# A change to a kernel

A Trainium2 kernel in raw Bass. Each change is traced through the code before it is run; then its result is given, and at the end why.

## The inputs

From the reference program:

~~~python
D_MODEL = 1024
BATCH = 1
SEQ = 256
DEPTH = 1
DN_HEADS = 4
DN_HEAD_DIM = 128
DN_WIDTH = DN_HEADS * DN_HEAD_DIM
DN_CONV = 4
DN_CHUNK = 64
MB_HEADS = 8
MB_HEAD_DIM = 64
MB_WIDTH = MB_HEADS * MB_HEAD_DIM
MB_BLOCK = 256
MB_TOPK = 3
MB_QCHUNK = 32
N_BRANCH = 2
IN_COLS = 4 * DN_WIDTH + 2 * DN_HEADS + 4 * MB_WIDTH + N_BRANCH * D_MODEL
NORM_EPS = 1e-6
LRU_W = 256
LRU_BLOCKS = 4
LRU_BLOCK_W = LRU_W // LRU_BLOCKS
LRU_C = 8.0
CONV_W = 4
MLSTM_HEADS = 4
MLSTM_HEAD_DIM = 64
MLSTM_W = MLSTM_HEADS * MLSTM_HEAD_DIM
MLSTM_CHUNK = 64
SB_HEADS = 4
SB_HEAD_DIM = 64
SB_W = SB_HEADS * SB_HEAD_DIM
SB_BLOCK = 128
FF = ((8 * D_MODEL // 3 + 255) // 256) * 256
EPS = 1e-6
SPLIT_SIZES = (LRU_W, LRU_W, 2 * MLSTM_W, MLSTM_W, MLSTM_W, MLSTM_HEADS, MLSTM_HEADS,
               SB_W, SB_W, SB_W, D_MODEL, D_MODEL, D_MODEL)
IN_COLS_2 = sum(SPLIT_SIZES)
GRID_W = 64
N_MEM = 256
HEAD_DIM = 64
NA_HEADS = 6
NA_WIDTH = NA_HEADS * HEAD_DIM
NA_WIN_ROWS = 8
NA_WIN_COLS = 16
def setup_inputs(seed=0):
    out = dict(first_inputs(seed))
    for name, value in second_inputs(seed + 1).items():
        if name != "x":
            out[name + "_2"] = value
    for name, value in third_inputs(seed + 2).items():
        if name != "x":
            out[name + "_3"] = value
    return out
def setup_inputs(seed=0):
    import zlib
    import numpy as np
    out = dict(_drawn_inputs(seed))
    spreads = {}
    factors = {'g_pre': 3.109,
     'g_post': 3.6,
     'dn_norm_g': 3.835,
     'norm_mix_g_2': 2.998,
     'lru_ba_2': 8.0,
     'lru_bx_2': 8.0,
     'mlstm_ig_b_2': 31.297,
     'norm_mix_g_3': 3.825,
     'norm_mem_g_3': 26.001,
     'na_rpb_3': 35.48,
     'rw_mu_w_3': 33.098,
     'rw_w2_3': 8.598,
     'rw_a0_3': 3.324,
     'rw_k_k_3': 43.4,
     'rw_k_a_3': 4.801,
     'rw_ln_g_3': 45.096,
     'rw_ln_b_3': 43.984,
     'norm_ffn_g_3': 23.167,
     'norm_final_g_3': 8.112,
     'norm_ffn_g_2': 5.696}
    for name, (base, spread) in spreads.items():
        noise = np.random.default_rng([zlib.crc32(name.encode()), seed]).standard_normal(out[name].shape)
        drawn = base * np.exp(spread * noise) if base else spread * noise
        out[name] = jnp.asarray(drawn.astype(out[name].dtype))
    for name, factor in factors.items():
        out[name] = (out[name] * factor).astype(out[name].dtype)
    return out
~~~

## The kernel

This version passes the check below. Parts that the changes do not touch are left out, as marked.

~~~python
from collections import Counter
from contextlib import ExitStack
import concourse.bass as bass
from concourse import mybir
import numpy as np
F32 = mybir.dt.float32
ALU = mybir.AluOpType
ACT = mybir.ActivationFunctionType
AX_X = mybir.AxisListType.X
P = 128
S = 256
TT = S // P
D = 1024
DC = D // P
BANK = 512
TILE = 512
RING = 6
SLOT = DC * TILE
PAD = 4
# ... lines 20 to 27 left out
FF = ((8 * D // 3 + 255) // 256) * 256
FFC = FF // P
NA_H, RW_H, MEM_H, HD = 6, 6, 4, 64
RW_W = RW_H * HD
RW_M = RW_H * 2 * TT
GRID = 64
NA_ROWS, NA_COLS = 8, 16
EXP, CAP, EFF = 16, 2 * S // 16, 2 * D
# ... lines 36 to 99 left out
        self.engine, self.sem, self.n = engine, sem, 0
# ... lines 101 to 111 left out
        self.ring = sb("ring", RING * SLOT)
        self.chan = sb("chan", 20, CHW)
        self.tok = sb("tok", TT * 3840)
        self.xs = sb("xs", TT, D)
        self.small = sb("small", TT, 16)
        self.x = sb("x", TT, D)
        self.xn = sb("xn", TT, D)
        self.hT = sb("hT", DC, S)
# ... lines 120 to 127 left out
        self.ps = ctx.enter_context(nc.psum_tensor("ps", [P, 8, BANK], F32))
        def sem(name):
            return ctx.enter_context(nc.semaphore(name))
        self.sem = sem
# ... lines 132 to 134 left out
        self.w_landed = [sem(f"w_landed{u}") for u in range(RING)]
        self.tile_done = [sem(f"tile_done{u}") for u in range(RING)]
        self.psum_free = [sem(f"psum_free{u}") for u in range(2)]
# ... lines 138 to 140 left out
        self.products = sem("products")
        self.vectors = sem("vectors")
# ... lines 143 to 145 left out
        self.count = {"products": 0, "vectors": 0, "activations": 0, "pools": 0, "loads": 0}
# ... lines 147 to 150 left out
    def tokens(self, width):
        return self.tok[:, 0:TT * width].rearrange("p (t n) -> p t n", t=TT)
# ... lines 153 to 160 left out
    def const(self, name):
        at, n = self.places[name]
        return self.constants[:, at:at + n]
# ... lines 164 to 166 left out
    def starts(self):
        return self.count["products"], self.count["vectors"], self.count["activations"]
    def advance(self, **steps):
        for name, n in steps.items():
            self.count[name] += n
# ... lines 172 to 184 left out
    for slot, before, dst, src in loads:
        sp.wait_ge(k.tile_done[slot], before + 1)
        sp.dma_start(dst, src).then_inc(k.w_landed[slot], 16)
def each_tile(engine, n, first_slot, body, skip=0):
    if n // 2 > skip // 2:
        with engine.Fori(skip // 2, n // 2) as i:
            for u in range(2):
                body(i, u, (first_slot + u) % 2)
    if n % 2 and skip < n:
        body(n // 2, 0, first_slot)
# ... lines 195 to 197 left out
        for part in parts:
# ... lines 199 to 207 left out
        for part in parts:
            part["skip"] = min(early, part["tiles"])
            assert part["skip"] in (0, 2, part["tiles"])
            early -= part["skip"]
    def tile(self, part, n, slot):
        dst = self.k.ring[:, slot * SLOT:(slot + 1) * SLOT].rearrange("p (c n) -> p c n", n=TILE)
        return dst[:, 0:self.chunks, 0:part["width"]], part["w"](n)
    def ahead(self):
        loads = []
        for part in self.parts:
# ... lines 218 to 221 left out
def project(k, hT, stream, narrow=None, vector=None, between=None, sync=None, gpsimd=None, ahead=()):
    nc = k.nc
    chunks = stream.chunks
    p0, v0, a0 = k.starts()
# ... lines 226 to 233 left out
    with nc.Block() as block:
        @block.sync
        def _(sp):
            if sync:
                sync(sp)
            for n, part in enumerate(stream.parts):
                beside(n, "sync", sp)
                def load(i, u, slot):
                    dst, src = stream.tile(part, 2 * i + u, slot)
                    sp.wait_ge(k.tile_done[slot], i + (part["start"][slot] + 1))
                    sp.dma_start(dst, src).then_inc(k.w_landed[slot], 16)
# ... lines 245 to 247 left out
        def _(pe):
            for index, part in enumerate(stream.parts):
                if narrow and index == 1:
                    w, out, n, landed = narrow
# ... lines 252 to 259 left out
                src = part.get("src", hT)
                def multiply(i, u, slot):
                    wt = k.ring[:, slot * SLOT:(slot + 1) * SLOT].rearrange("p (c n) -> p c n", n=TILE)
                    pe.wait_ge(k.w_landed[slot], i * 16 + 16 * (part["start"][slot] + 1))
                    pe.wait_ge(k.psum_free[slot], i + (part["copied"][slot] + 1))
                    if part["channel_major"]:
                        for n in range(width // P):
                            for c in range(chunks):
                                last = nc.tensor.matmul(k.ps[:, 2 * slot + n // 2, (n % 2) * S:(n % 2 + 1) * S],
                                                        wt[:, c, n * P:(n + 1) * P], src[:, c, 0:S],
                                                        start=c == 0, stop=c == chunks - 1)
                    else:
                        for t in range(TT):
                            for c in range(chunks):
                                last = nc.tensor.matmul(k.ps[:, 2 * slot + t, 0:width], src[:, c, t * P:(t + 1) * P],
                                                        wt[:, c, 0:width], start=c == 0, stop=c == chunks - 1)
                    last.then_inc(k.tile_done[slot], 1)
# ... lines 277 to 286 left out
                def copy(i, u, slot):
                    act.wait_ge(k.tile_done[slot], i + (part["start"][slot] + 2))
                    for b, n in copies(part):
                        last = nc.scalar.activation(part["out"](2 * i + u, b), shaped(k.ps[:, 2 * slot + b, 0:n], part),
                                                    part.get("func", ACT.Copy), scale=part.get("scale", 1.0))
                    last.then_inc(k.psum_free[slot], 1)
# ... lines 293 to 302 left out
    k.advance(products=1 if narrow else 0, activations=1 if narrow else 0)
def wait_copied(k, dve, part):
    first, n = part["first_slot"], part["tiles"]
    for slot, m in ((first, (n + 1) // 2), (1 - first, n // 2)):
# ... lines 307 to 311 left out
    def tile(n):
        return w[0, :, bass.ds(n * width + first, width)].rearrange("(c p) n -> p c n", p=P)
# ... lines 314 to 326 left out
def tok_part(k, w, col, width, tiles, rows, at, func=ACT.Copy):
    return {"w": columns(w, col, width), "width": width, "tiles": tiles, "channel_major": False,
            "out": to_tok(k, rows, at, width), "func": func}
def gate_part(k, w, col, tiles, gate, chunk=0):
# ... lines 331 to 343 left out
        for half in range(2):
# ... lines 345 to 348 left out
        self.rows = k.xs
        self.mixed = k.xn[:, :, :].rearrange("p t n -> p (t n)").rearrange("p (c s) -> p c s", s=S)
        self.before = self.STEPS if earlier else Counter()
# ... lines 352 to 355 left out
        self.turned, self.hT_act, self.hT_dve = (m.turned, m.hT_act, m.hT_dve) if m else [k.sem(f"{name}_{what}") for what in ("turned", "hT_act", "hT_dve")]
# ... lines 357 to 377 left out
                    last = nc.tensor.matmul(k.ps[:, i % 4, n * S:(n + 1) * S], w[:, c, (2 * p + n) * P:(2 * p + n + 1) * P], br["rows"](c),
                                            start=c == 0, stop=c == br["chunks"] - 1)
# ... lines 380 to 382 left out
                last.then_inc(k.tile_done[br["slot"]], 1)
def merge_branches(k, dve, m):
    nc = k.nc
    for p in range(DC // 2):
        pair = slice(2 * p, 2 * p + 2)
        for b, br in enumerate(m.branches):
# ... lines 389 to 394 left out
                dve.wait_ge(k.tile_done[br["slot"]], br["before"] + 2)
            sums = k.ps[:, i % 4, :].rearrange("p (c s) -> p c s", s=S)
            gate = br["gate"][:, pair, :]
# ... lines 398 to 410 left out
    slot, before = m.out[c // 4]
# ... lines 412 to 422 left out
        last = k.nc.tensor.transpose(k.ps[:, 4 + 2 * t + c // 4, c % 4 * P:(c % 4 + 1) * P], m.rows[:, t, c * P:(c + 1) * P], k.const("ident"))
# ... lines 424 to 428 left out
        last = k.nc.scalar.activation(k.hT[:, c, t * P:(t + 1) * P], k.ps[:, 4 + 2 * t, c * P:(c + 1) * P], ACT.Copy, scale=gain(c))
# ... lines 430 to 433 left out
        last = k.nc.vector.tensor_scalar(k.hT[:, c, t * P:(t + 1) * P], k.ps[:, 5 + 2 * t, (c - DC // 2) * P:(c - DC // 2 + 1) * P], gain(c), None, ALU.mult)
# ... lines 435 to 437 left out
        self.sums, self.half, self.root, self.rstd = [k.stat[:, 8 * n:8 * n + 8] for n in range(4)]
# ... lines 439 to 442 left out
def first_merge(k, m, tiles, ahead):
    nc = k.nc
    st = MergeStats(k)
    gate, gain = k.tok[:, 1536:1536 + D], k.tok[:, 2560:2560 + D]
# ... lines 447 to 459 left out
            issue(k, sp, [tile["load"] for tile in tiles])
# ... lines 461 to 484 left out
                pe.wait_ge(k.w_landed[tile["slot"]], 16 * (tile["before"] + 1))
# ... lines 486 to 494 left out
            project_rows(mixed_tile, 2, 1, range(DC)).then_inc(k.tile_done[mixed_tile["slot"]], 1)
            project_rows(narrow_tile, 3, 1, range(DC)).then_inc(k.tile_done[narrow_tile["slot"]], 1)
# ... lines 497 to 544 left out
                    act.wait_ge(k.tile_done[mixed_tile["slot"]], mixed_tile["before"] + 2)
# ... lines 546 to 549 left out
                    act.wait_ge(k.tile_done[narrow_tile["slot"]], narrow_tile["before"] + 2)
# ... lines 551 to 605 left out
def convolve(k, dve, first, chunks, weights, dst):
    nc = k.nc
    for tap in range(4):
        for c in range(chunks):
            src = k.chan[:, first + c, PAD - 3 + tap:PAD - 3 + tap + S]
# ... lines 611 to 616 left out
class GateFill:
# ... lines 618 to 622 left out
        for w, gate in tiles:
# ... lines 624 to 630 left out
        for i, (slot, before, gate) in enumerate(self.tiles):
# ... lines 632 to 645 left out
    def copy(self, k, act, unit):
        slot, before, gate = self.tiles[unit // 2]
        if unit % 2 == 0:
            act.wait_ge(self.done, unit // 2 + 1)
        else:
            act.wait_ge(k.tile_done[slot], before + 2)
        pair = slice(unit % 2 * 2, unit % 2 * 2 + 2)
        k.nc.scalar.activation(gate[:, pair, :], k.ps[:, unit % 4, :].rearrange("p (c s) -> p c s", s=S), ACT.Sigmoid).then_inc(self.read, 1)
# ... lines 654 to 662 left out
        before = 4 * (n - 1)
# ... lines 664 to 673 left out
    before = 4 * 5
# ... lines 675 to 685 left out
def invert_vector(k, dve, A_t, A21_t, X, Y, U, whole, whole_done):
# ... lines 687 to 690 left out
    def sums(bank, at=0):
        return k.ps[:, bank, at:at + 256].rearrange("p (m n) -> p m n", m=4)
    for n in range(1, 6):
        before = 4 * (n - 1)
# ... lines 695 to 701 left out
    before = 4 * 5
# ... lines 703 to 724 left out
    for half in range(2):
# ... lines 726 to 745 left out
def head(k, x, ahead):
    nc = k.nc
    early, late = parameter_loads(k)
    rstd, sums = k.stat[:, 0:TT], k.stat[:, TT:2 * TT]
    rows = k.tok[:, 0:2 * D]
    cw = condition(k)
    turned_bank = (4, 5, 7, 0)
    p0, v0, a0 = k.starts()
# ... lines 754 to 777 left out
            nc.tensor.transpose(k.ps[:, 6, P:2 * P], k.param_rows[:, 0, :], k.const("ident")).then_inc(k.products, 1)
# ... lines 779 to 792 left out
                        last = nc.tensor.transpose(chunk(c)[:, t * P:(t + 1) * P], k.xn[:, t, c * P:(c + 1) * P], k.const("ident"))
# ... lines 794 to 848 left out
    k.advance(pools=1, products=DC // 2 + 2, vectors=2 + TT + MOD_TILES // 2, activations=2 + MOD_TILES // 2)
# ... lines 850 to 855 left out
        self.tok = self.take(2 * TT * 512)
# ... lines 857 to 863 left out
        self.beta, self.g, self.g_neg, self.G, self.eG, self.eGr, self.t1, self.t2 = [k.stat[:, 8 * n:8 * n + 8] for n in range(8)]
        self.ea, self.G_neg = k.stat[:, 64:68], k.stat[:, 72:80]
def delta_inputs(k, s, parts):
# ... lines 867 to 872 left out
    p0, v0, a0 = k.starts()
    p0, a0 = p0 + 1, a0 + 1
# ... lines 875 to 884 left out
    post_gate_landed, post_gate_done = [k.sem(f"post_gate_{what}") for what in ("landed", "done")]
    def sync(sp):
        for dst, src in late:
# ... lines 888 to 913 left out
        nc.vector.tensor_tensor(diag, over(k.const("ident"), 8), along(s.G, P), ALU.mult).then_inc(k.vectors, 1)
# ... lines 915 to 962 left out
        nc.tensor.transpose(k.ps[:, 5, 0:P], k.param_rows[:, 1, :], k.const("ident"))
# ... lines 964 to 972 left out
        def copy(act):
            act.wait_ge(post_gate_done, n + 1)
            nc.scalar.copy(post_gate_rows(k)[:, n * TILE:(n + 1) * TILE], k.ps[:, 6 + n, :])
# ... lines 976 to 991 left out
                nc.tensor.transpose(k.ps[:, 4 + t, h * P:(h + 1) * P], qkv[:, 4 + h, t * P:(t + 1) * P], k.const("ident"))
                last = nc.tensor.transpose(k.ps[:, 6 + t, h * P:(h + 1) * P], qkv[:, 8 + h, t * P:(t + 1) * P], k.const("ident"))
# ... lines 994 to 1017 left out
def delta_and_attention(k, s, fill, qT, kT, v, scale, mask, gate, out, yT, ahead):
# ... lines 1019 to 1032 left out
    half = MB_H // 2
# ... lines 1034 to 1042 left out
    def sums(u):
# ... lines 1044 to 1052 left out
    turned, copied, mixed, finished = [k.sem(f"moba_{what}") for what in ("turned", "copied", "mixed", "finished")]
    y_turned, zeroed = k.sem("first_y_turned"), k.sem("delta_zeroed")
    with nc.Block() as block:
# ... lines 1056 to 1063 left out
        def _(pe):
            more = fill.products(k, pe)
# ... lines 1066 to 1069 left out
                last = nc.tensor.transpose(k.ps[:, 4 + n // 4, (n % 4) * P:(n % 4 + 1) * P], A(n), k.const("ident"))
# ... lines 1071 to 1139 left out
                        last = nc.tensor.transpose(k.ps[:, bank + c // 2, c % 2 * S + t * P:c % 2 * S + (t + 1) * P], src[:, t, c * P:(c + 1) * P], k.const("ident"))
# ... lines 1141 to 1241 left out
        def _(act):
# ... lines 1243 to 1245 left out
            def copy(u):
                act.wait_ge(turned, u + 1)
                n = keys(u) // P * half * P
                b = turned_bank[u]
                nc.scalar.copy(probs_t[u], k.ps[:, b:b + n // BANK, :].rearrange("p b n -> p (b n)")).then_inc(copied, 1)
# ... lines 1251 to 1256 left out
            nc.scalar.activation(s.t1, s.t1, ACT.Sqrt, bias=k.const("eps"), scale=1.0 / DN_D).then_inc(out_root, 1)
# ... lines 1258 to 1273 left out
def first_layer(k, x):
    nc, w = k.nc, k.ins["w_in"]
    k.tiles[0:MOD_TILES] = [1] * MOD_TILES
    rows = k.tokens(1536)
    stream = Stream(k, [
# ... lines 1279 to 1288 left out
    project(k, k.hT, stream, narrow=(k.narrow_w[:, 0:64].rearrange("p (c n) -> p c n", n=8), k.small[:, :, 0:8], 8, 16 * LATE), ahead=fill.loads[0:2], **beside)
# ... lines 1290 to 1300 left out
    stream = second_layer_stream(k)
# ... lines 1302 to 1322 left out
def lru_and_weights(k, s, parts, out):
# ... lines 1324 to 1327 left out
    p0, v0, a0 = k.starts()
# ... lines 1329 to 1336 left out
    def sync(sp):
        sp.wait_ge(k.pools, q0 + 1)
        for n, name in enumerate(("lru_wa_2", "lru_wx_2")):
            for half in range(2):
                q = slice(64 * half, 64 * half + 64)
                src = k.ins[name][0].rearrange("(c r) i j -> r i c j", r=2)[half]
                sp.dma_start(s.gates_w[q, n, :, q], src).then_inc(k.loads, 16)
# ... lines 1344 to 1370 left out
    def rows(act):
# ... lines 1372 to 1379 left out
        nc.scalar.activation(r, k.chan[:, 2:4, PAD:PAD + S], ACT.Gelu_apprx_tanh).then_inc(k.activations, 1)
    def vector(dve):
# ... lines 1382 to 1387 left out
        dve.sem_inc(k.vectors, 1)
        dve.wait_ge(k.activations, SOFTPLUS)
        nc.vector.scalar_tensor_tensor(out=s.f, in0=s.f, scalar=0.0, in1=s.mag, op0=ALU.min, op1=ALU.subtract).then_inc(k.vectors, 1)
# ... lines 1391 to 1396 left out
        nc.vector.tensor_tensor(s.diag, over(k.const("ident"), 8), along(s.rows, P), ALU.mult).then_inc(k.vectors, 1)
        wait_copied(k, dve, parts[1])
        convolve(k, dve, 4, 4, lambda tap, c: k.col("conv_mlstm_w_2", tap * 4 + c), s.qk)
        dve.sem_inc(k.vectors, 1)
# ... lines 1401 to 1427 left out
def memory_and_sticks(k, s, fill, out, yT, m):
# ... lines 1429 to 1432 left out
    W = S + P
# ... lines 1434 to 1444 left out
    lifted, weighed, scored, weights = [k.sem(f"mlstm_{what}") for what in ("lifted", "weighed", "scored", "weights")]
    turned, copied, mixed, finished = [k.sem(f"mlstm_{what}") for what in ("turned", "copied", "mixed", "finished")]
    z_done, z_read, kept, summed, inside, summed_up = [k.sem(f"sticks_{what}") for what in ("z_done", "z_read", "kept", "summed", "inside", "summed_up")]
    passed, exps, sticks_done, y_copied, y_turned = [k.sem(f"sticks_{what}") for what in ("passed", "exps", "done", "y_copied", "y_turned")]
    with nc.Block() as block:
        @block.sync
        def _(sp):
            issue(k, sp, m.loads[2:3])
            sp.dma_start(*m.loads[1][2:]).then_inc(m.branches[1]["landed"], 16)
# ... lines 1454 to 1456 left out
        def _(pe):
            more = fill.products(k, pe)
# ... lines 1459 to 1468 left out
            def turn_weights(t):
                pe.wait_ge(weights, t + 1)
# ... lines 1471 to 1473 left out
                last.then_inc(turned, 1)
# ... lines 1475 to 1486 left out
            def sums(g):
# ... lines 1488 to 1495 left out
            def values(g):
                pe.wait_ge(exps, g + 1)
                for n, h in enumerate((2 * g, 2 * g + 1)):
# ... lines 1499 to 1502 left out
                    last = nc.tensor.matmul(k.ps[:, 4 + 2 * g, d], z[:, h, S:W], v(1, h), start=False, stop=True)
                last.then_inc(sticks_done, 1)
            def turn_y(bank, src):
                for c in range(2):
                    for t in range(TT):
                        last = nc.tensor.transpose(k.ps[:, bank, c * S + t * P:c * S + (t + 1) * P], src[:, t, c * P:(c + 1) * P], k.const("ident"))
# ... lines 1509 to 1525 left out
            sums(0)
# ... lines 1527 to 1530 left out
            sums(1)
# ... lines 1532 to 1539 left out
        def _(dve):
            for t in range(TT):
# ... lines 1542 to 1544 left out
                nc.vector.tensor_tensor(w_s[t], w_s[t], along(mu[t], (t + 1) * P), ALU.subtract).then_inc(lifted, 1)
            for t in range(TT):
# ... lines 1547 to 1553 left out
                last.then_inc(weights, 1)
                dve.wait_ge(weights, t + 1)
# ... lines 1556 to 1565 left out
            def read_sticks(g):
                dve.wait_ge(z_done, g + 1)
                k.vchain(nc.vector.tensor_scalar(z[:, pair(g)], k.ps[:, 4 + 2 * g:6 + 2 * g, 0:W], SB_D ** -0.5, None, ALU.mult))
                softplus_vector(k, dve, z[:, pair(g)], mag[:, pair(g)]).then_inc(z_read, 1)
            def keep(g):
# ... lines 1571 to 1573 left out
                nc.vector.tensor_tensor(sp_[:, pair(g), S:W], sp_[:, pair(g), S:W], over(k.const("upper_strict"), 2), ALU.mult).then_inc(inside, 1)
            def pass_on(g):
                dve.wait_ge(summed, g + 1)
                k.vchain(nc.vector.tensor_tensor(z[:, pair(g)], z[:, pair(g)], k.ps[:, 4 + 2 * g:6 + 2 * g, 0:W], ALU.subtract))
                nc.vector.tensor_tensor(z[:, pair(g), 0:P], z[:, pair(g), 0:P], over(k.const("neg_not_upper_strict"), 2), ALU.add)
                nc.vector.tensor_tensor(z[:, pair(g), S:W], z[:, pair(g), S:W], over(k.const("neg_not_upper_strict"), 2), ALU.add).then_inc(passed, 1)
# ... lines 1580 to 1595 left out
        def _(act):
# ... lines 1597 to 1600 left out
            def copy(t):
                act.wait_ge(turned, t + 1)
                nc.scalar.copy(w_t[t].rearrange("p j h q -> p (j h q)"), k.ps[:, turned_bank[t]:turned_bank[t] + t + 1, :].rearrange("p b n -> p (b n)")).then_inc(copied, 1)
# ... lines 1604 to 1608 left out
                nc.scalar.activation(z[:, pair(g)], z[:, pair(g)], ACT.Exp).then_inc(exps, 1)
            weigh(0)
            weigh(1)
            copy(0)
            fill.copy(k, act, 0)
            copy(1)
            fill.copy(k, act, 1)
            softplus(0)
            fill.copy(k, act, 2)
            softplus(1)
            fill.copy(k, act, 3)
            exponential(0)
            act.wait_ge(y_turned, 1)
            nc.scalar.copy(yT[:, 0:2, :], k.ps[:, 5, :].rearrange("p (c s) -> p c s", s=S))
            fill.copy(k, act, 4)
            exponential(1)
            fill.copy(k, act, 5)
            fill.copy(k, act, 6)
            fill.copy(k, act, 7)
def ffn_slot(k, slot):
    return k.ring[:, slot * SLOT:(slot + 1) * SLOT].rearrange("p (g c n) -> p g c n", g=2, n=S)
def ffn_part(k):
    w = k.ins["w_ffn_in_2"][0].rearrange("(c p) (g n) -> p g c n", p=P, g=2)
    return {"w": lambda n: w[:, :, :, bass.ds(n * S, S)], "width": 2 * S, "tiles": FF // S}
class FfnStream(Stream):
    def tile(self, part, n, slot):
        return ffn_slot(self.k, slot), part["w"](n)
def gated_ffn(k, dst, stream, early, ahead):
# ... lines 1637 to 1681 stand in the diff
        for slot, first, n in ((2, 0, 4), (3, 4, 4), (4, 8, 4), (5, 12, 4), (0, 16, 4), (1, 20, 2)):
            before = k.claim(slot)
            self.tiles.append((slot, before, first, n))
            w = k.ins["w_ffn_out_2"][0][first * P:(first + n) * P, :].rearrange("(c p) n -> p c n", p=P)
            self.loads.append((slot, before, k.slot(slot, D)[:, 0:n, :], w))
        self.early, self.late = self.loads[0:4], self.loads[4:6]
        self.out_done, self.added, self.scaled, self.stats_ready, self.twice_ready, self.weighed = [
            k.sem(f"ffn_{what}") for what in ("out_done", "added", "scaled", "stats_ready", "twice_ready", "weighed")]
        self.normed, self.turned, self.hT_act, self.hT_dve = [k.sem(f"ffn_{what}") for what in ("normed", "turned", "hT_act", "hT_dve")]
        self.gain_landed = k.sem("ffn_gain_landed")
        self.before = Counter()
        self.rows = k.xn
    def wait_out(self, k, engine, t, h):
        if (t, h) == (1, 1):
            slot, before, _, _ = self.tiles[3]
            engine.wait_ge(k.tile_done[slot], before + 2)
        else:
            engine.wait_ge(self.out_done, self.before["out_done"] + 2 * t + h + 1)
    def tile_of(self, c):
        return next(tile for tile in self.tiles if tile[2] <= c < tile[2] + tile[3])
def ffn_out(k, f, act_t, first, ahead):
    nc = k.nc
    st = MergeStats(k)
    at = FFC * S + 2 * BANK
    gain = k.tok[:, at:at + D]
    gain_of = lambda c: k.col("norm_mix_g_3", c)
    first_done = k.sem("third_first_done")
    q = st.half
    def cols(h):
        return slice(h * BANK, (h + 1) * BANK)
    with nc.Block() as block:
        @block.sync
        def _(sp):
            sp.dma_start(gain, k.ins["final_norm_g_2"].partition_broadcast(P)).then_inc(f.gain_landed, 16)
            issue(k, sp, ahead)
            issue(k, sp, [first["load"]])
        @block.tensor
        def _(pe):
            def product(t, h, c, order):
                slot, before, at_c, n = f.tile_of(c)
                if (t, h) == (0, 0) and c == at_c:
                    pe.wait_ge(k.w_landed[slot], 16 * (before + 1))
                return nc.tensor.matmul(k.ps[:, 4 + 2 * t + h, :], act_t[:, c * S + t * P:c * S + (t + 1) * P], k.slot(slot, D)[:, c - at_c, cols(h)],
                                        start=c == order[0], stop=c == order[-1])
            order = list(range(FFC))
# ... lines 1727 to 1732 left out
            for c in order[0:16]:
# ... lines 1734 to 1736 left out
                if c == at_c + n - 1 and slot in (0, 1, 2, 3):
                    last.then_inc(k.tile_done[slot], 1)
# ... lines 1739 to 1741 left out
            for c in order[16:22]:
# ... lines 1743 to 1745 left out
                if c in (11, 15):
                    last.then_inc(k.tile_done[f.tile_of(c)[0]], 1)
            def project_rows(bank, t, chunks):
                for c in chunks:
                    last = nc.tensor.matmul(k.ps[:, bank, 0:first["width"]], k.hT[:, c, t * P:(t + 1) * P], k.slot(first["slot"], TILE)[:, c, 0:first["width"]],
                                            start=c == 0, stop=c == DC - 1)
                return last
            pe.wait_ge(k.w_landed[first["slot"]], 16 * (first["before"] + 1))
# ... lines 1754 to 1759 left out
            project_rows(1, 1, range(DC)).then_inc(k.tile_done[first["slot"]], 1)
        @block.vector
        def _(dve):
            dve.wait_ge(f.gain_landed, 16)
            for t in range(TT):
                for h in range(2):
# ... lines 1766 to 1768 left out
                    nc.vector.tensor_tensor(k.xs[:, t, cols(h)], k.x[:, t, cols(h)], gain[:, cols(h)], ALU.mult).then_inc(f.scaled, 1)
# ... lines 1770 to 1778 left out
                nc.vector.tensor_scalar(k.xn[:, t, :], k.xs[:, t, :], r_next, None, ALU.mult).then_inc(f.normed, 1)
                nc.vector.tensor_scalar(k.x[:, t, :], k.xs[:, t, :], r, None, ALU.mult)
                turned_vector(k, dve, f, t, gain_of)
        @block.scalar
        def _(act):
            k.achain(nc.scalar.activation(st.half[:, 7:8], k.const("eps"), ACT.Sqrt))
            for t in range(TT):
                for h in range(2):
                    act.wait_ge(f.added, 2 * t + h + 1)
                    k.achain(nc.scalar.activation(k.ps[:, 2, :], k.x[:, t, cols(h)], ACT.Square, accum_out=st.sums[:, 2 * t + h:2 * t + h + 1]))
# ... lines 1789 to 1791 left out
                for h in range(2):
                    act.wait_ge(f.scaled, 2 * t + h + 1)
                    k.achain(nc.scalar.activation(k.ps[:, 3, :], k.xs[:, t, cols(h)], ACT.Square, accum_out=st.sums[:, 4 + 2 * t + h:5 + 2 * t + h]))
                nc.scalar.activation(q[:, TT + t:TT + t + 1], st.sums[:, 4 + 2 * t:5 + 2 * t], ACT.Identity, bias=st.sums[:, 5 + 2 * t:6 + 2 * t]).then_inc(f.weighed, 1)
# ... lines 1796 to 1798 left out
            rows = k.tokens(768)
            for t in range(TT):
                if t == 0:
                    act.wait_ge(first_done, 1)
                else:
                    act.wait_ge(k.tile_done[first["slot"]], first["before"] + 2)
                nc.scalar.copy(rows[:, t, 0:first["width"]], k.ps[:, t, 0:first["width"]])
def second_layer_first_tiles(k):
# ... lines 1807 to 1811 left out
    return [
        {"slot": mixed_slot, "before": mixed_before, "width": 2 * S,
         "load": (mixed_slot, mixed_before, k.slot(mixed_slot, TILE)[:, :, 0:S], cols(1024, S)),
         "other_half": (k.slot(mixed_slot, TILE)[:, :, S:2 * S], cols(2056, S))},
        {"slot": narrow_slot, "before": narrow_before, "width": S + 8,
         "load": (narrow_slot, narrow_before, k.slot(narrow_slot, TILE)[:, :, 0:S + 8], cols(1280, S + 8))},
# ... lines 1818 to 1826 left out
def second_layer(k, stream):
# ... lines 1828 to 1834 left out
    m = Merge(k, "second", [{"rows": lambda c, n=n: k.chan[:, (0, 4, 6)[n] + c, PAD:PAD + S], "w": k.ins[name][0], "chunks": 2,
                             "gate": k.gates(3, n), **({"at": 2 * D, "landed": k.sem("second_b_landed")} if n == 1 else {})} for n, name in enumerate(names)],
# ... lines 1837 to 1840 left out
    stream = FfnStream(k, [ffn_part(k)])
# ... lines 1842 to 1845 left out
    stream = third_layer_stream(k)
    ffn_out(k, f, act, first, stream.ahead())
    return stream
def load_bias(k, sp, tiles, landed):
# ... lines 1850 to 1852 left out
    for r in range(n_rows):
        at = GRID * (1 - r % 2)
        for i in range(n_rows):
            first = (NA_ROWS - 1 - r + i) * cols + NA_COLS - 1 - (GRID - 1)
            src = bass.AP(tensor=rpb.tensor, offset=rpb.offset + first, ap=[[1, GRID], [rows * cols, NA_H], [1, GRID]])
            sp.dma_start(tiles[r // 2][at:at + GRID, :, i * GRID:(i + 1) * GRID], src).then_inc(landed, 16)
class RwkvScratch:
    def __init__(self, k):
# ... lines 1861 to 1877 left out
        W = RW_M * 64
# ... lines 1879 to 1900 left out
def rwkv_inputs(k, s, shifted_parts):
# ... lines 1902 to 1906 left out
    p0, v0, a0 = k.starts()
# ... lines 1908 to 1913 left out
    mem_landed, mem_summed, mem_normed, mem_turned, mem_ready = [k.sem(f"mem_{what}") for what in ("landed", "summed", "normed", "turned", "ready")]
# ... lines 1915 to 1942 left out
    def vector(dve):
# ... lines 1944 to 1949 left out
        for d in range(2):
            mix(6, 9, d, 0)
            for n in range(9):
                dst = (r, kt, v)[n // 3][:, 3 * d + n % 3, :]
# ... lines 1954 to 1957 left out
        for d in range(2):
            mix(15, 1, d, 9 * d)
            dst = lat[:, d, :]
# ... lines 1961 to 1963 left out
        dve.sem_inc(k.vectors, 1)
# ... lines 1965 to 1974 left out
        nc.vector.tensor_tensor(decay, L, w_log, ALU.subtract).then_inc(k.vectors, 1)
# ... lines 1976 to 1984 left out
        dve.sem_inc(k.vectors, 1)
# ... lines 1986 to 1990 left out
        dve.sem_inc(k.vectors, 1)
# ... lines 1992 to 1998 left out
    def latent(act):
# ... lines 2000 to 2002 left out
        act.sem_inc(k.activations, 1)
# ... lines 2004 to 2016 left out
    def sigmoids(dst, bias, t):
        def read(act):
# ... lines 2019 to 2021 left out
            nc.scalar.copy(k.tokens(768)[:, t, RW_W:2 * RW_W], k.ps[:, 7, 0:RW_W]).then_inc(k.activations, 1)
        return read
    def sums(pe):
# ... lines 2025 to 2033 left out
    def decays(act):
# ... lines 2035 to 2041 left out
        act.sem_inc(k.activations, 1)
# ... lines 2043 to 2049 left out
def rwkv(k, s, fill, out):
# ... lines 2051 to 2057 left out
    xn = out.rearrange("p t n -> p (t n)")
# ... lines 2059 to 2065 left out
    p0, v0, a0 = k.starts()
    with nc.Block() as block:
        @block.tensor
        def _(pe):
            for n, (lhs, rhs) in enumerate(kinds):
                if n >= 2:
                    pe.wait_ge(k.vectors, v0 + n - 1)
# ... lines 2073 to 2116 left out
    p0, v0, a0 = k.starts()
    with nc.Block() as block:
        @block.tensor
        def _(pe):
# ... lines 2121 to 2136 left out
            def block_products(bank, lhs, rhs, g, lhs_cols, rhs_cols, rows, to):
                for m in range(8):
                    for j in range(2):
                        q, dst = slice(64 * j + rows, 64 * j + rows + 32), slice(64 * j + to, 64 * j + to + 32)
# ... lines 2141 to 2175 left out
    p0, v0, a0 = k.starts()
# ... lines 2177 to 2269 left out
def group_norm_and_attentions(k, s, fill, out, branch_loads):
# ... lines 2271 to 2277 left out
    scored, shifted, probs, turned, copied, mixed, finished = [k.sem(f"third_{what}") for what in (
        "scored", "shifted", "probs", "probs_turned", "probs_copied", "mixed", "finished")]
    y_turned, y_copied, gains_landed = k.sem("third_y_turned"), k.sem("third_y_copied"), k.sem("rwkv_gains_landed")
    def chan(chunk, h):
# ... lines 2282 to 2286 left out
    def tile(u):
        return u % LOCAL // 2
    def sums(u):
# ... lines 2290 to 2299 left out
    with nc.Block() as block:
# ... lines 2301 to 2310 left out
        def _(pe):
            more = fill.products(k, pe)
# ... lines 2313 to 2498 left out
            def copy(u):
                act.wait_ge(turned, u + 1)
                n = TT * half(u) * P
                nc.scalar.copy(s.probs_t[u % 2][:, 0:n], k.ps[:, bank(u):bank(u) + 2, :].rearrange("p b n -> p (b n)")[:, 0:n]).then_inc(copied, 1)
# ... lines 2503 to 2528 left out
class Annex:
    def __init__(self, k, tiles):
        chan = k.chan[:, :, :].rearrange("p c s -> p (c s)")[:, 0:SLOT]
# ... lines 2532 to 2535 left out
    def load(self, sp, q):
        sp.dma_start(self.places[q], self.tiles[q](0)).then_inc(self.landed[q], 16)
# ... lines 2538 to 2546 left out
def third_merge_and_experts(k, m, ahead, tiles, annex, out):
    nc = k.nc
    tok = k.tok
# ... lines 2550 to 2561 left out
    LOGITS, AFFINITY, PLACES, JUNK = 4, 6, 7, 2
    n_tiles = len(tiles)
# ... lines 2564 to 2567 left out
    def load(sp, e, q, u, before):
        sp.wait_ge(k.tile_done[u], before)
        sp.sem_inc(refills, 1)
        sp.dma_start(k.ring[:, u * SLOT:(u + 1) * SLOT], tiles[q](e)).then_inc(k.w_landed[u], 16)
    hT = k.hT[:, :, :].rearrange("p c s -> p (c s)")
    xn = k.xn[:, :, :].rearrange("p t n -> p (t n)")
# ... lines 2574 to 2581 left out
    GATHERED = Y + 1
# ... lines 2583 to 2586 left out
    silu, hidden, turned, act_ready = k.sem("silu"), k.sem("hidden"), k.sem("turned"), k.sem("act_ready")
# ... lines 2588 to 2590 left out
    p0, v0, a0 = k.starts()
# ... lines 2592 to 2611 left out
    with nc.Block() as block:
# ... lines 2613 to 2655 left out
        def _(pe):
# ... lines 2657 to 2721 left out
            def landed(e, q, opening):
                if opening and q in annex.places:
                    pe.wait_ge(annex.landed[q], 16)
                    return
                u, turn_of_ring = ring_place(q, opening)
                pe.wait_ge(k.w_landed[u], e * (16 * first) + 16 * (base[u] + 1 + turn_of_ring))
# ... lines 2728 to 2794 left out
        def _(act):
            def gate(e, opening=False):
                tile_is_done(act, e, last_gate, opening)
                act.wait_ge(hidden, e + 1)
                nc.scalar.activation(gated, k.ps[:, GATE, :], ACT.Silu).then_inc(silu, 1)
# ... lines 2800 to 2827 left out
        def _(dve):
            def tokens(n, chunks=slice(0, DC), bank=GATHERED):
                dve.wait_ge(gathered, n + 1)
                rows = k.ps[:, bank, 0:DC * CAP].rearrange("p (c n) -> p c n", c=DC)
                nc.vector.tensor_tensor(xe[:, chunks, :], rows[:, chunks, :], along(k.row_gain[:, chunks], CAP), ALU.mult).then_inc(xe_ready, 1)
# ... lines 2833 to 2835 left out
            def up(e, opening=False):
                dve.wait_ge(silu, e + 2)
                dve.wait_ge(turned, e + 1)
                tile_is_done(dve, e, last_up, opening)
                nc.vector.tensor_tensor(hidden_rows, gated, k.ps[:, UP, :], ALU.mult).then_inc(hidden, 1)
# ... lines 2841 to 2846 left out
            def shift(t):
                sums = k.ps[:, LOGITS + t, 0:EXP]
# ... lines 2849 to 2873 left out
            for n in range(CAP // 8):
                src = k.ps[0:EXP, AFFINITY, 0:S] if n == 0 else work
# ... lines 2876 to 2986 left out
~~~

## The check

Each version is built for the chip and then run in the instruction-level simulator with its race detector on. The run must end, and the outputs must be finite and agree with the reference within bounds. A version can fail by a data race, a semaphore race, a deadlock, NaN or inf, wrong values, a read of memory that it has not written, or a refusal by the build. The simulator fills memory that was never written with NaN and refuses most reads of bytes that still belong to an earlier tile.

## Change 1, to the kernel above

~~~diff
--- before.py
+++ after.py
@@ -1637,45 +1637,190 @@
     nc = k.nc
     part, = stream.parts
     n_tiles, first, start, free = part["tiles"], part["first_slot"], part["start"], part["copied"]
-    half = k.tok[:, FFC * S:FFC * S + 2 * BANK].rearrange("p (u n) -> p u n", u=2)
-    silu_done = [k.sem(f"silu_done{u}") for u in range(2)]
+    half_dc, W = DC // 2, S
+    sums = k.xn[:, :, :].rearrange("p t n -> p (t n)").rearrange("p (s c n) -> p s c n", s=4, c=half_dc)
+    weights = k.chan[:, :, :].rearrange("p c s -> p (c s)")[:, 0:SLOT].rearrange("p (s c n) -> p s c n", s=4, c=half_dc)
+    rows = [k.xs[:, :, :].rearrange("p t n -> p (t n)").rearrange("p (b n) -> p b n", n=W),
+            k.tok[:, FFC * S:FFC * S + 8 * W].rearrange("p (b n) -> p b n", n=W)]
+    P1, U2, U3, P5, GATE0, GATE1, UP0, UP1 = range(8)
+    products = {name: n for n, name in enumerate(("p1", "p2", "p5", "p6", "p3", "p7", "p4"))}
+    vectors = {name: n for n, name in enumerate(("c11", "t1", "t2", "c12", "t3", "c22", "act0", "t4", "act1"))}
+    last_vectors = {name: n for n, name in enumerate(name for name in vectors if name[0] != "t")}
+    activations = {name: n for n, name in enumerate(("p1", "p5", "gate0", "u2", "u3", "gate1"))}
+    p0, v0, a0 = k.starts()
+    OPENING = 8
+    turned = k.sem("ffn_act_turned")
+    def product_done(engine, n, name):
+        engine.wait_ge(k.products, p0 + len(products) * n + products[name] + 1)
+    def vector_done(engine, n, name):
+        within = vectors if n + 1 < n_tiles else last_vectors
+        engine.wait_ge(k.vectors, v0 + OPENING + len(vectors) * n + within[name] + 1)
+    def opening_done(engine, count):
+        engine.wait_ge(k.vectors, v0 + count)
+    def weight_sum_done(engine, n, name):
+        if n == 0:
+            opening_done(engine, {"t1": 1, "t2": 3, "t4": 6, "t3": 7}[name])
+        else:
+            vector_done(engine, n - 1, name)
+    def activation_done(engine, n, name):
+        engine.wait_ge(k.activations, a0 + len(activations) * n + activations[name] + 1)
+    def slot_of(n):
+        return (first + n) % 2
+    def landed(engine, n):
+        engine.wait_ge(k.w_landed[slot_of(n)], 16 * (start[slot_of(n)] + n // 2 + 1))
+    def turned_copied(engine, n):
+        engine.wait_ge(k.psum_free[slot_of(n)], free[slot_of(n)] + n // 2 + 2)
+    def raw(n, g, kh):
+        return ffn_slot(k, slot_of(n))[:, g, kh * half_dc:(kh + 1) * half_dc, :]
+    def tokens(t, kh):
+        return k.hT[:, kh * half_dc:(kh + 1) * half_dc, t * P:(t + 1) * P]
+    def buffer(n, which):
+        return rows[n % 2][:, which, :]
+    def chain_sums(n):
+        return k.ps[:, 3 * (n % 2), 0:W]
+    def up_sums(n):
+        return k.ps[:, 3 * (n % 2) + 1, 0:W]
+    def gate_sums(n):
+        return k.ps[:, 3 * (n % 2) + 2, 0:W]
+    def turn_bank(n):
+        return 6 + n % 2
     with nc.Block() as block:
         @block.sync
         def _(sp):
-            def load(i, u, slot):
-                dst, src = stream.tile(part, 2 * i + u, slot)
-                sp.wait_ge(k.tile_done[slot], i + (start[slot] + 1))
-                sp.dma_start(dst, src).then_inc(k.w_landed[slot], 16)
-            each_tile(sp, n_tiles, first, load, skip=part["skip"])
+            for n in range(part["skip"], n_tiles):
+                slot = slot_of(n)
+                dst_n, src = stream.tile(part, n, slot)
+                sp.wait_ge(k.tile_done[slot], start[slot] + n // 2 + 1)
+                sp.dma_start(dst_n, src).then_inc(k.w_landed[slot], 16)
             issue(k, sp, ahead)
         @block.tensor
         def _(pe):
-            def multiply(i, u, slot):
-                w = ffn_slot(k, slot)
-                pe.wait_ge(k.w_landed[slot], i * 16 + 16 * (start[slot] + 1))
-                pe.wait_ge(k.psum_free[slot], i + (free[slot] + 1))
-                for g in range(2):
-                    for n in range(2):
-                        for c in range(DC):
-                            last = nc.tensor.matmul(k.ps[:, 2 * slot + g, n * S:(n + 1) * S], w[:, g, c, n * P:(n + 1) * P],
-                                                    k.hT[:, c, :], start=c == 0, stop=c == DC - 1)
-                last.then_inc(k.tile_done[slot], 1)
-            each_tile(pe, n_tiles, first, multiply)
+            def multiply(out, rows_of, weights_of, fresh, freed=None):
+                for c in range(half_dc):
+                    last = nc.tensor.matmul(out, rows_of[:, c, :], weights_of[:, c, :], start=fresh and c == 0, stop=c == half_dc - 1, skip_group_check=True)
+                    if freed and c == 0:
+                        last.then_inc(freed, 1)
+                return last
+            def turn(n):
+                if n >= 2:
+                    turned_copied(pe, n - 2)
+                for t, name in ((0, "act0"), (1, "act1")):
+                    vector_done(pe, n, name)
+                    for h in range(2):
+                        last = nc.tensor.transpose(k.ps[:, turn_bank(n), h * S + t * P:h * S + (t + 1) * P], buffer(n, (UP0, UP1)[t])[:, h * P:(h + 1) * P], k.const("ident"))
+                last.then_inc(turned, 1)
+            for n in range(n_tiles):
+                landed(pe, n)
+                if n >= 2:
+                    activation_done(pe, n - 2, "gate1")
+                multiply(chain_sums(n), tokens(0, 0), raw(n, 0, 0), True).then_inc(k.products, 1)
+                if n >= 2:
+                    vector_done(pe, n - 2, "c11")
+                multiply(gate_sums(n), tokens(0, 1), raw(n, 0, 1), True).then_inc(k.products, 1)
+                if n == 0:
+                    opening_done(pe, 2)
+                if n >= 2:
+                    vector_done(pe, n - 2, "c12")
+                weight_sum_done(pe, n, "t1")
+                multiply(up_sums(n), sums[:, 0], weights[:, 0], True).then_inc(k.products, 1)
+                if n == 0:
+                    opening_done(pe, 4)
+                weight_sum_done(pe, n, "t2")
+                activation_done(pe, n, "p1")
+                multiply(chain_sums(n), sums[:, 1], weights[:, 1], False).then_inc(k.products, 1)
+                weight_sum_done(pe, n, "t4")
+                activation_done(pe, n, "p5")
+                multiply(up_sums(n), sums[:, 3], raw(n, 1, 1), False).then_inc(k.products, 1)
+                if n == 0:
+                    opening_done(pe, OPENING)
+                weight_sum_done(pe, n, "t3")
+                activation_done(pe, n, "u2")
+                multiply(chain_sums(n), sums[:, 2], weights[:, 2], False, freed=k.tile_done[slot_of(n)]).then_inc(k.products, 1)
+                if n >= 1:
+                    turn(n - 1)
+                activation_done(pe, n, "u3")
+                multiply(chain_sums(n), tokens(1, 1), weights[:, 3], False).then_inc(k.products, 1)
+            turn(n_tiles - 1)
         @block.scalar
         def _(act):
             issue(k, act, early)
-            def gate(i, u, slot):
-                act.wait_ge(k.tile_done[slot], i + (start[slot] + 2))
-                act.wait_ge(k.psum_free[slot], i + (free[slot] + 1))
-                nc.scalar.activation(half[:, slot, :], k.ps[:, 2 * slot, :], ACT.Silu).then_inc(silu_done[slot], 1)
-            each_tile(act, n_tiles, first, gate)
+            def copy(n, dst_n, src, name):
+                product_done(act, n, name)
+                nc.scalar.copy(dst_n, src).then_inc(k.activations, 1)
+            def turned_copy(n):
+                act.wait_ge(turned, n + 1)
+                nc.scalar.copy(dst[:, 2 * S * n:2 * S * (n + 1)], k.ps[:, turn_bank(n), :]).then_inc(k.psum_free[slot_of(n)], 1)
+            for n in range(n_tiles):
+                if n >= 2:
+                    vector_done(act, n - 2, "act1")
+                copy(n, buffer(n, P1), chain_sums(n), "p1")
+                copy(n, buffer(n, P5), up_sums(n), "p5")
+                vector_done(act, n, "c11")
+                nc.scalar.activation(buffer(n, GATE0), buffer(n, GATE0), ACT.Silu).then_inc(k.activations, 1)
+                copy(n, buffer(n, U2), chain_sums(n), "p6")
+                copy(n, buffer(n, U3), chain_sums(n), "p7")
+                if n >= 1:
+                    turned_copy(n - 1)
+                product_done(act, n, "p4")
+                nc.scalar.activation(buffer(n, GATE1), chain_sums(n), ACT.Silu).then_inc(k.activations, 1)
+            turned_copy(n_tiles - 1)
         @block.vector
         def _(dve):
-            def up(i, u, slot):
-                dve.wait_ge(silu_done[slot], i + 1)
-                nc.vector.tensor_tensor(dst[:, bass.ds(i * (4 * S) + 2 * S * u, 2 * S)], half[:, slot, :], k.ps[:, 2 * slot + 1, :], ALU.mult)\
-                    .then_inc(k.psum_free[slot], 1)
-            each_tile(dve, n_tiles, first, up)
+            def add(out, a, b, op=ALU.add):
+                nc.vector.tensor_tensor(out, a, b, op).then_inc(k.vectors, 1)
+            def weight_sums(n, name):
+                if name == "t1":
+                    landed(dve, n)
+                    add(weights[:, 0], raw(n, 1, 0), raw(n, 0, 0), ALU.subtract)
+                elif name == "t2":
+                    weight_sum_done(dve, n, "t1")
+                    add(weights[:, 1], raw(n, 1, 1), weights[:, 0], ALU.subtract)
+                elif name == "t3":
+                    add(weights[:, 2], raw(n, 1, 1), raw(n, 1, 0), ALU.subtract)
+                else:
+                    weight_sum_done(dve, n, "t2")
+                    add(weights[:, 3], raw(n, 0, 1), weights[:, 1], ALU.subtract)
+            weight_sums(0, "t1")
+            add(sums[:, 0], tokens(1, 0), tokens(1, 1))
+            weight_sums(0, "t2")
+            opening_done(dve, 2)
+            add(sums[:, 1], sums[:, 0], tokens(0, 0), ALU.subtract)
+            opening_done(dve, 4)
+            add(sums[:, 3], tokens(0, 1), sums[:, 1], ALU.subtract)
+            weight_sums(0, "t4")
+            weight_sums(0, "t3")
+            add(sums[:, 2], tokens(0, 0), tokens(1, 0), ALU.subtract)
+            for n in range(n_tiles):
+                more = n + 1 < n_tiles
+                product_done(dve, n, "p2")
+                activation_done(dve, n, "p1")
+                if n >= 2:
+                    dve.wait_ge(turned, n - 1)
+                add(buffer(n, GATE0), gate_sums(n), buffer(n, P1))
+                product_done(dve, n, "p5")
+                if more:
+                    weight_sums(n + 1, "t1")
+                product_done(dve, n, "p6")
+                if more:
+                    weight_sums(n + 1, "t2")
+                product_done(dve, n, "p3")
+                activation_done(dve, n, "u2")
+                add(buffer(n, UP0), up_sums(n), buffer(n, U2))
+                product_done(dve, n, "p7")
+                if more:
+                    weight_sums(n + 1, "t3")
+                activation_done(dve, n, "u3")
+                add(buffer(n, UP1), buffer(n, U3), buffer(n, P5))
+                activation_done(dve, n, "gate0")
+                vector_done(dve, n, "c12")
+                add(buffer(n, UP0), buffer(n, GATE0), buffer(n, UP0), ALU.mult)
+                product_done(dve, n, "p4")
+                if more:
+                    weight_sums(n + 1, "t4")
+                activation_done(dve, n, "gate1")
+                vector_done(dve, n, "c22")
+                add(buffer(n, UP1), buffer(n, GATE1), buffer(n, UP1), ALU.mult)
+    k.advance(products=len(products) * n_tiles, vectors=OPENING + len(vectors) * (n_tiles - 1) + len(last_vectors), activations=len(activations) * n_tiles)
 class FfnOut:
     def __init__(self, k):
         self.tiles, self.loads = [], []
~~~

### Trace

1. The diff has one hunk, the body of `gated_ffn`.
   - Names: `half` and `silu_done` go. New are `sums` (all of `xn`, 2048 columns), `weights` (first 4096 columns of flat `chan`), `rows` (all of `xs`, and `tok` from 5632) and `turned`.
   - Counters `k.products`, `k.vectors` and `k.activations` are used and advanced at the end.
   - sync: the `Fori` loop becomes a Python loop.
   - tensor: seven products per tile in banks 0-2 or 3-5, and transposes in bank 6 or 7.
   - scalar: copies, two Silu and a turned copy. vector: operand sums and elementwise products.

2. Shapes. FF = 2816, so `n_tiles` is 11 and FFC is 22. `sums` needs 4·4·128 = 2048 columns, equal to TT·D. `weights` needs 4·4·256 = 4096, equal to SLOT. `rows[1]` covers 5632 to 7680, and `tok` is TT·3840 = 7680, so it ends exactly at the edge. `gain` in `ffn_out` starts at 6656 and overlaps it, but its DMA is issued in a later block.

3. Is the algebra right? Let A be tokens (t, kh) and B weights (kh, g).
   - S1 = A21+A22, S2 = S1−A11, S4 = A12−S2, S3 = A11−A21. T1 = B12−B11, T2 = B22−T1, T3 = B22−B12.
   - `weights[:, 3]` is B21−T2, the negative of the usual T4.
   - Chain bank: A11B11, then +S2T2 (U2), +S3T3 (U3), +A22(B21−T2), which gives C21 because of the reversed sign.
   - Gate bank: A12B21, added to P1, gives C11. Up bank: S1T1+S4B22, plus U2, gives C12. U3+P5 gives C22.
   - All four agree with the Winograd form. The first operand has 128 tokens and the moving one 256 columns, so rows are tokens.

4. Output layout. The transpose writes `h * S + t * P` from `buffer(...)[:, h * P:(h + 1) * P]`. `ffn_out` reads `act_t[:, c * S + t * P:...]`; with c = 2n+h the address is 512n + 256h + 128t, which matches.

5. Do counts match issue order?
   - Opening on vector: t1 1, S1 2, t2 3, S2 4, S4 5, t4 6, t3 7, S3 8. The dictionary has 1, 3, 6, 7, and `OPENING` is 8.
   - Tile 0: c11, t1, t2, c12, t3, c22, act0, t4, act1, the order of `vectors`, values v0+9 to v0+17. Tile 5 starts at v0+54. Tile 10 omits the t names and uses five values, v0+99 to v0+103; `advance` adds 8+90+5 = 103.
   - Products p1, p2, p5, p6, p3, p7, p4 and activations p1, p5, gate0, u2, u3, gate1 are issued in dictionary order. Each counter is raised by one engine, and here only by its compute instructions, so no wait has two possible meanings.

6. Could a raw slot be reloaded too early? `freed=k.tile_done[...]` fires on the first p7 matmul. The last PE raw read is p3, and the TensorE page of the Trainium skill says matmuls complete in program order. Vector's raw reads are t1 to t4; PE waits t4 before p3 and t3 before p7. Load n waits `start + n // 2 + 1`, the value left by tile n−2. One increment per tile stays, so later claims keep their values.

7. Are the weight sums overwritten while read? t1(n+1) waits p5(n); t2 waits p6; t3 waits p7; t4 waits p4. Vector's read of T1 by t2(n) is covered by the earlier `vector_done(n-1, "c12")`. The read of T2 by t4(n) precedes the wait on t1(n+1). In the opening, S2 waits 2, S4 waits 4, t2 waits t1 and t4 waits t2. PE waits 2, 4 and 8 before using S1, S2 and S3; the t4 wait of 6 covers S4.

8. PSUM. Tile 2 reuses bank 0 after gate1(0), bank 2 after c11(0), bank 1 after c12(0). Within a tile p6 waits copy p1, p3 waits copy p5, p7 waits u2, p4 waits u3. Readers wait for the product's last matmul. The three sums sit in separate banks, so by the PSUM page a `start` in one clears no bits of another, and `start=False` adds onto set bits. Transposes use 6 and 7; turn(n) waits the copy of n−2 at `free + (n-2)//2 + 2`. No bank is shared between engines at once.

9. Row buffers. Tile 2 copies P1 after act1(0), which follows c11, c12 and c22 of tile 0. Vector's write of GATE0 in tile 2 waits `turned` ≥ 1, so UP0 and UP1 of tile 0 have been transposed. act0 waits c12 and gate0; act1 waits c22 and gate1. Every buffer is written before its first read.

10. Is there a cycle? In tile n, PE reaches turn(n−1) before p4(n) and needs act1(n−1). That needs p4(n−1) and gate1(n−1), both earlier. Scalar's `turned_copy(n-1)` follows u3(n) and needs turn(n−1), then gate1(n) needs p4(n). Vector's t1(n+1) needs the load freed by p7(n−1). At n = 10 no t sum is awaited, and the final turn needs act1(10). Each chain runs backwards in time.

11. Legality. Vector inputs start in quadrant 0 with at most one PSUM tensor. Scalar and vector PSUM reads are fp32. GpSimd is not used.

12. Are the borrowed buffers free? `hT` is the only visible input besides the weights; `ffn_out` writes `xs` and `xn` before its printed reads and takes the residual from `k.x`. `chan` is harder: the flat view also covers the pad columns that `convolve` reads at `PAD - 3 + tap`. Printed convolutions run before this block. In the third layer `mix(6, 9, d, 0)` may read shifted channel rows with pads; its lines, and any later clearing of pads, are left out. If pads written here are read as zeros there, values would be wrong. The printed lines neither show nor exclude that read.

13. Forecast: synchronisation, algebra and layout hold on every printed line. The riskiest new access in printed code is the early release of the raw slot, closed for the PE's own reads by the increment on the first p7 matmul and for vector's by the t4 and t3 waits before p3 and p7. The remaining doubt is the pad columns of `chan`, which would show as wrong values. A pass is the likelier outcome.

Verdict before the run: it passes the check (chance of passing: 60 in 100).

### Result

The version passed the check. It also gave the right result on a Trainium2 chip.

## Why change 1 passed

A near version failed with a data race:

~~~text
RaceCondition: Single-core race (core 0)
WRITE(ring) without proper synchronization with prior op READ(ring) which is PE instruction #1482, but this WRITE is only synchronized with PE instructions through #1477. The current op is SDMA packets on HWDGE queue of SP (qSPDynamicHW) engines 0,1,2,3,4,5,6,7,8,9,10,11,12,13,14,15 (#70 on engine 0).
Prior Instruction I-2914 :  PE Matmult wait:S[activations]>=16 out=[dt.float32@ps_set+512:[[4096, 128], [1, 256]]] in=[dt.float32@ring_set+7168:[[24576, 128], [1, 256]], dt.float32@xn_set+1536:[[2048, 128], [1, 128]]] start_tensor_calc=False stop_tensor_calc=False tile_size=(128, 128) tile_position=(0, 0) 
[cut]
~~~

From that version to this one (the hunks that bear on the fault; 5 others are left out):

~~~diff
--- before.py
+++ after.py
@@ -1694,7 +1696,9 @@
         @block.tensor
         def _(pe):
-            def multiply(out, rows_of, weights_of, fresh):
+            def multiply(out, rows_of, weights_of, fresh, freed=None):
                 for c in range(half_dc):
                     last = nc.tensor.matmul(out, rows_of[:, c, :], weights_of[:, c, :], start=fresh and c == 0, stop=c == half_dc - 1, skip_group_check=True)
+                    if freed and c == 0:
+                        last.then_inc(freed, 1)
                 return last
             def turn(n):
@@ -1727,12 +1731,10 @@
                 weight_sum_done(pe, n, "t4")
                 activation_done(pe, n, "p5")
-                last = multiply(up_sums(n), sums[:, 3], raw(n, 1, 1), False)
-                last.then_inc(k.products, 1)
+                multiply(up_sums(n), sums[:, 3], raw(n, 1, 1), False).then_inc(k.products, 1)
                 if n == 0:
                     opening_done(pe, OPENING)
                 weight_sum_done(pe, n, "t3")
-                pe.sem_inc(k.tile_done[slot_of(n)], 1)
                 activation_done(pe, n, "u2")
-                multiply(chain_sums(n), sums[:, 2], weights[:, 2], False).then_inc(k.products, 1)
+                multiply(chain_sums(n), sums[:, 2], weights[:, 2], False, freed=k.tile_done[slot_of(n)]).then_inc(k.products, 1)
                 if n >= 1:
                     turn(n - 1)
~~~

The tightest point is releasing a ring slot before its tile is finished. The last PE read of the raw weights is p3, `raw(n, 1, 1)`. Here `freed=k.tile_done[slot_of(n)]` puts the increment on the first p7 matmul. An increment on an engine instruction fires at its completion, and PE matmuls complete in program order (Trainium skill, PSUM and TensorE pages), so p3 has finished. The vector reads end before it through the t4 and t3 waits.

The near version raised the same semaphore with `pe.sem_inc(k.tile_done[slot_of(n)], 1)` after p3. The PSUM page says a sequencer-only increment waits for dispatch, not completion.

The message fits: ring+7168 is 4096 + 2048 + 1024, which is slot 1, g=1, kh=1, c=0. xn+1536 is `sums[:, 3]`, and ps+512 is bank 1. So the read is p3's first matmul of an even tile, and the writer is an SP load synchronised only through #1477. That this load is the slot's next one is likely.

The 5 hunks left out are not judged here; whether any of them bears on another fault was not run.

The trace in hindsight. The forecast was right. Step 6 decided it: p3 is the last raw PE read, and the release rides on p7. One sentence of step 10 is false as written: at n = 10 the PE still waits for t sums, since `weight_sum_done(pe, n, "t1")` and its like wait for `vector_done(9, ...)`; only the sums of a tile 11 are neither made nor awaited, so the conclusion of no cycle stands. Step 5's v0+54 and v0+99 to v0+103, step 2's 7680 and step 6's wait value recount correctly. The open doubt in step 12, the pad columns of `chan` and the left-out third-layer reads, rested on unseen lines; the pass shows no error beyond the bounds from it, on this check and on the chip. Step 6 did not contrast its completion-attached increment with a sequencer increment, which is what the near version had.

To carry over. When a change releases a buffer early on the PE, check that the increment sits on the last reader, on a matmul issued after it or on an explicit drain, not on a bare `sem_inc` with no wait or drain that covers the last reader, and that every other engine's reads are waited for before the buffer is written again.
